# A change to a kernel

A Trainium2 kernel in Tile for eight cores. Each change is traced through the code before it is run; then its result is given, and at the end why.

## The inputs

From the reference program:

~~~python
D_MODEL = 1024
BATCH = 1
SEQ = 256
DEPTH = 1
N_META = 16
CONV_W = D_MODEL // 2
CONV_GROUPS = 8
LRU_W = D_MODEL // 2
LRU_HEADS = 8
D_MIX = CONV_W + LRU_W
D_IN = 2 * CONV_W + 2 * LRU_W
CONV_K = 31
LRU_CONV_K = 4
RG_C = 8.0
N_EXPERTS = 32
TOP_K = 4
D_EXPERT = D_MODEL
SWIGLU_ALPHA = 1.702
SWIGLU_LIMIT = 7.0
NORM_EPS = 1e-6
LN_EPS = 1e-5
kernel_name = "hymba_conformer_rglru_moe_block"
_drawn_inputs = setup_float32
def setup_float32(seed: int = 0) -> dict:
    key = jax.random.key(0)
    ks = jax.random.split(key, 24)
    f32 = jnp.float32
    L = DEPTH
    nrm = lambda k, shape, fan_in: jax.random.normal(k, shape, f32) * (fan_in ** -0.5)
    small = lambda k, shape, s=0.02: jax.random.normal(k, shape, f32) * s
    blk = LRU_W // LRU_HEADS
    u = jax.random.uniform(ks[14], (L, LRU_W), f32, 0.9, 0.999)
    a0 = u ** (1.0 / RG_C)
    lam = jnp.log(a0) - jnp.log1p(-a0)
    return {
        "x": jax.random.normal(ks[0], (BATCH, SEQ, D_MODEL), f32),
        "meta_tokens": jax.random.normal(ks[1], (N_META, D_MODEL), f32),
        "g_mix": 1.0 + small(ks[2], (L, D_MODEL)),
        "w_in": nrm(ks[3], (L, D_MODEL, D_IN), D_MODEL),
        "conv_dw_w": nrm(ks[4], (L, CONV_K, CONV_W), CONV_K),
        "conv_dw_b": small(ks[5], (L, CONV_W)),
        "conv_ln_g": 1.0 + small(ks[6], (L, CONV_W)),
        "conv_ln_b": small(ks[7], (L, CONV_W)),
        "lru_conv_w": nrm(ks[8], (L, LRU_CONV_K, LRU_W), LRU_CONV_K),
        "lru_conv_b": small(ks[9], (L, LRU_W)),
        "lru_wa": nrm(ks[10], (L, LRU_HEADS, blk, blk), blk),
        "lru_ba": small(ks[11], (L, LRU_W)),
        "lru_wx": nrm(ks[12], (L, LRU_HEADS, blk, blk), blk),
        "lru_bx": small(ks[13], (L, LRU_W)),
        "lru_lambda": lam,
        "w_out": nrm(ks[15], (L, D_MIX, D_MODEL), D_MIX),
        "g_ffn": 1.0 + small(ks[16], (L, D_MODEL)),
        "w_router": nrm(ks[17], (L, D_MODEL, N_EXPERTS), D_MODEL),
        "b_router": small(ks[18], (L, N_EXPERTS), 0.01),
        "w_gate_up": nrm(ks[19], (L, N_EXPERTS, D_MODEL, 2 * D_EXPERT), D_MODEL),
        "b_gate_up": small(ks[20], (L, N_EXPERTS, 2 * D_EXPERT)),
        "w_down": nrm(ks[21], (L, N_EXPERTS, D_EXPERT, D_MODEL), D_EXPERT),
        "b_down": small(ks[22], (L, N_EXPERTS, D_MODEL)),
        "g_final": 1.0 + small(ks[23], (D_MODEL,)),
    }
def setup_float32(seed=0):
    import zlib
    import numpy as np
    out = dict(_drawn_inputs(seed))
    spreads = {}
    factors = {'lru_ba': 14.985, 'lru_bx': 10.75, 'b_gate_up': 5.563, 'b_down': 6.398, 'g_final': 8.45}
    for name, (base, spread) in spreads.items():
        noise = np.random.default_rng([zlib.crc32(name.encode()), seed]).standard_normal(out[name].shape)
        drawn = base * np.exp(spread * noise) if base else spread * noise
        out[name] = __import__('jax').numpy.asarray(drawn.astype(out[name].dtype))
    for name, factor in factors.items():
        out[name] = (out[name] * factor).astype(out[name].dtype)
    return out
def setup_inputs():
    return {k: jnp.asarray(v).astype(jnp.bfloat16) for k, v in setup_float32(0).items()}
~~~

## The kernel

This version passes the check below.

~~~python
import concourse.bass as bass
import concourse.tile as tile
from concourse import mybir
A = ("core_a", "core_b", "hbm")
F32 = mybir.dt.float32
BF = mybir.dt.bfloat16
OP = mybir.AluOpType
AF = mybir.ActivationFunctionType
GROUPS = [list(range(8))]
T = 272
NM = 16
C = 64
FALLBACK = True
def input_shard_spec():
    return {
        "conv_dw_w": (None, None, A),
        "conv_dw_b": (None, A),
        "conv_ln_g": (None, A),
        "conv_ln_b": (None, A),
        "lru_conv_w": (None, None, A),
        "lru_conv_b": (None, A),
        "lru_wa": (None, A, None, None),
        "lru_ba": (None, A),
        "lru_wx": (None, A, None, None),
        "lru_bx": (None, A),
        "lru_lambda": (None, A),
        "w_out": (None, None, A),
        "w_router": (None, A, None),
        "w_gate_up": (None, A, None, None),
        "b_gate_up": (None, A, None),
        "w_down": (None, A, None, None),
        "b_down": (None, A, None),
    }
class K:
    pass
def kernel(tc, ins, outs):
    nc = tc.nc
    with (
        tc.sbuf_pool(name="const", bufs=1) as cp,
        tc.sbuf_pool(name="w", bufs=30) as wp,
        tc.psum_pool(name="ps", bufs=8) as pp,
    ):
        body(tc, nc, ins, outs, cp, wp, pp)
def body(tc, nc, ins, outs, cp, wp, pp):
    V, S, G, PE, SP = nc.vector, nc.scalar, nc.gpsimd, nc.tensor, nc.sync
    def sb(name, shape, dt, tag=None):
        return cp.tile(shape, dt, name=name, tag=tag or name)
    def ps(name, shape, dt=F32):
        return pp.tile(shape, dt, name=name, tag="ps")
    pid = SP.partition_id()
    pid_v = V.partition_id()
    warm = sb("warm", [128, 512], BF)
    V.memset(warm[:], 1.0)
    onesf = sb("onesf", [128, 128], F32)
    V.memset(onesf[:], 1.0)
    ones = warm[:, 0:128]
    ident = sb("ident", [128, 128], BF)
    G.affine_select(out=ident[:], in_=ones, pattern=[[-1, 128]], compare_op=OP.is_equal,
                    fill=0.0, base=0, channel_multiplier=1)
    identf = sb("identf", [128, 128], F32)
    G.affine_select(out=identf[:], in_=onesf[:], pattern=[[-1, 128]], compare_op=OP.is_equal,
                    fill=0.0, base=0, channel_multiplier=1)
    ssq = sb("ssq", [128, 3], F32)
    V.memset(ssq[:], 1.0)
    nh = sb("nh", [128, 7], F32)
    V.memset(nh[:, 0:6], -0.5)
    V.memset(nh[:, 6:7], 0.5)
    eps = sb("eps", [128, 1], F32)
    V.memset(eps[:], 1e-6)
    def warmup(n):
        wps = ps("wps", [128, 512])
        for _ in range(n):
            PE.matmul(wps[:], lhsT=ones, rhs=warm[:], start=True, stop=True)
    warmup(7)
    xm = sb("xm", [NM, 1024], BF)
    xt = sb("xt", [128, 2, 1024], BF, "t4a")
    x0 = ins["x"][0]
    for i in range(2):
        SP.dma_start(out=xt[:, i, :], in_=x0[i * 128:(i + 1) * 128, :])
    gro = sb("gro", [16, 128], BF)
    SP.dma_start(out=xm[:], in_=ins["meta_tokens"][:, :])
    SP.dma_start(out=gro[0:8, :], in_=ins["g_mix"][0].rearrange("(k p) -> k p", p=128))
    win = sb("win", [128, 8, 2, 128], BF, "t4b")
    w_in = ins["w_in"][0]
    for half, lo, base in ((0, 0, 0), (1, 0, 512), (0, 64, 1024), (1, 64, 1536)):
        SP.dma_start(
            out=win[:, :, half, lo:lo + 64],
            in_=w_in[:, bass.ds(pid * 64 + base, 64)].rearrange("(k p) c -> p k c", p=128),
        )
    wgu = ins["w_gate_up"][0]
    wdn = ins["w_down"][0]
    wt = {}
    flight = []
    def stream(key, src, shape=(128, 2048), view=None):
        t = wp.tile([128, 2048], BF, name="w", tag="w")
        dst = t[:] if view is None else view(t)
        bi = SP.dma_start(out=dst, in_=src)
        if len(flight) >= 3:
            tc.add_manual_dep(bi.ins, flight[-3].ins.name,
                              mybir.DependencyInfo(mybir.DependencyClass.Sync, mybir.DependencyReason.DATA),
                              reason="bounded weight queue")
        flight.append(bi)
        wt[key] = t
    def gu(e, k):
        stream(("g", e, k), wgu[e, k * 128:(k + 1) * 128, :])
    for k in range(2):
        gu(0, k)
    NR = 42
    vr = sb("vr", [NR, 128], BF)
    idx = {}
    r = 0
    for n in ("conv_dw_b", "conv_ln_g", "conv_ln_b", "lru_conv_b", "lru_ba", "lru_bx", "lru_lambda"):
        idx[n] = r
        G.dma_start(out=vr[r:r + 1, 0:64], in_=ins[n][0:1, :])
        r += 1
    cw = r
    SP.dma_start(out=vr[r:r + 31, 0:64], in_=ins["conv_dw_w"][0])
    lw = r + 31
    SP.dma_start(out=vr[lw:lw + 4, 0:64], in_=ins["lru_conv_w"][0])
    r = lw + 4
    gu(0, 2)
    wax = sb("wax", [128, 2, 64], BF)
    for q, n in enumerate(("lru_wa", "lru_wx")):
        SP.dma_start(out=wax[64:128, q, :], in_=ins[n][0, 0])
    wo = sb("wo", [128, 8, 128], BF)
    for hh in range(2):
        SP.dma_start(
            out=wo[hh * 64:hh * 64 + 64, :, :],
            in_=ins["w_out"][0, hh * 512:(hh + 1) * 512, :].rearrange("(r p) c -> p r c", p=64),
        )
    for k in range(3, 6):
        gu(0, k)
    for e in range(4):
        for k in range(8):
            if (e, k) >= (0, 6):
                gu(e, k)
    for b in range(4):
        for e in range(4):
            src = wdn[e, :, b * 256:(b + 1) * 256].rearrange("(f p) n -> p f n", p=128)
            if (b, e) == (3, 3):
                for h in range(2):
                    stream(("d", e, b, h), src[:, 4 * h:4 * h + 4, :],
                           view=lambda t: t[:, 0:1024].rearrange("p (f n) -> p f n", f=4))
            else:
                stream(("d", e, b), src, view=lambda t: t[:].rearrange("p (f n) -> p f n", f=8))
    gmp = ps("gmp", [128, 8])
    PE.matmul(gmp[:], lhsT=gro[0:8, :], rhs=ident[0:8, 0:8], start=True, stop=True)
    gmf = sb("gmf", [128, 8], F32)
    V.tensor_copy(gmf[:], gmp[:])
    junk = sb("junk", [128, 1024], BF)
    for i in range(2):
        S.activation(junk[:], xt[:, i, :], AF.Square, accum_out=ssq[:, i:i + 1])
    xmj = sb("xmj", [NM, 1024], BF, "dg")
    V.scalar_tensor_tensor(out=xmj[:], in0=xm[:], scalar=1.0, in1=xm[:], op0=OP.mult, op1=OP.mult, accum_out=ssq[0:NM, 2:3])
    rst = sb("rst", [128, 3], F32)
    V.tensor_scalar(out=rst[:], in0=ssq[:], scalar1=1.0 / 1024, scalar2=1e-6, op0=OP.mult, op1=OP.add)
    G.tensor_tensor(out=rst[:], in0=rst[:], in1=nh[:, 0:3], op=OP.pow)
    gmp = ps("gmp", [128, 8])
    PE.matmul(gmp[:], lhsT=gro[0:8, :], rhs=ident[0:8, 0:8], start=True, stop=True)
    gmf = sb("gmf", [128, 8], F32)
    V.tensor_copy(gmf[:], gmp[:])
    junk = sb("junk", [128, 1024], BF)
    for i in range(2):
        S.activation(junk[:], xt[:, i, :], AF.Square, accum_out=ssq[:, i:i + 1])
    xmj = sb("xmj", [NM, 1024], BF, "dg")
    V.scalar_tensor_tensor(out=xmj[:], in0=xm[:], scalar=1.0, in1=xm[:], op0=OP.mult, op1=OP.mult, accum_out=ssq[0:NM, 2:3])
    rst = sb("rst", [128, 3], F32)
    V.tensor_scalar(out=rst[:], in0=ssq[:], scalar1=1.0 / 1024, scalar2=1e-6, op0=OP.mult, op1=OP.add)
    G.tensor_tensor(out=rst[:], in0=rst[:], in1=nh[:, 0:3], op=OP.pow)
    G.dma_start(out=gro[8:16, :], in_=ins["g_ffn"][0].rearrange("(k p) -> k p", p=128))
    wr = sb("wr", [128, 32], BF)
    G.dma_start(out=wr[:], in_=ins["w_router"][0])
    brt = sb("brt", [1, 32], BF)
    G.dma_start(out=brt[:], in_=ins["b_router"][0:1, :])
    bgu = sb("bgu", [8, 4, 256], BF)
    G.dma_start(out=bgu[:], in_=ins["b_gate_up"][0].rearrange("e (t n) -> t e n", t=8))
    bd = sb("bd", [4, 1024], BF)
    G.dma_start(out=bd[:], in_=ins["b_down"][0])
    gfin = sb("gfin", [128, 256], BF)
    gv = ins["g_final"][:].rearrange("(b n) -> b n", b=4)
    for b in range(4):
        G.dma_start(out=gfin[b * 32:(b + 1) * 32, :], in_=gv[b:b + 1, :].to_broadcast([32, 256]))
    trif = sb("trif", [128, 128], F32, "tf")
    G.affine_select(out=trif[:], in_=onesf[:], pattern=[[1, 128]], compare_op=OP.is_gt,
                    fill=0.0, base=0, channel_multiplier=-1)
    tri = sb("tri", [128, 128], BF)
    G.tensor_copy(tri[:], trif[:])
    blk = sb("blk", [128, 128], F32)
    id32 = sb("id32", [128, 32], F32)
    G.tensor_copy(id32[0:32, :], identf[0:32, 0:32])
    for u in range(1, 4):
        G.tensor_copy(id32[u * 32:u * 32 + 32, :], identf[u * 32:u * 32 + 32, u * 32:u * 32 + 32])
    G.tensor_copy(blk[:].rearrange("p (u v) -> p u v", u=4), id32[:].unsqueeze(1).to_broadcast([128, 4, 32]))
    d8f = sb("d8f", [8, 8, C], F32, "tf")
    G.memset(d8f[:], 1.0)
    G.affine_select(out=d8f[:], in_=d8f[:], pattern=[[-1, 8], [0, C]], compare_op=OP.is_equal,
                    fill=0.0, base=0, channel_multiplier=1)
    d8 = sb("d8", [8, 8 * C], BF)
    G.tensor_copy(d8[:], d8f[:].rearrange("p a b -> p (a b)"))
    iot = sb("iot", [128, C], BF)
    G.iota(iot[:], pattern=[[1, C]], base=0, channel_multiplier=0, allow_small_or_imprecise_dtypes=True)
    zw = sb("zw", [128, 256], BF)
    G.memset(zw[:], 0.0)
    zf = sb("zf", [128, 16], F32)
    V.tensor_reduce(out=zf[:], in_=identf[:].rearrange("p (u v) -> p v u", v=16), axis=mybir.AxisListType.X, op=OP.add)
    V.tensor_copy(zw[:, 128:144], zf[:])
    e0 = sb("e0", [128, 8], F32)
    G.memset(e0[:], 0.0)
    G.memset(e0[:, 0:1], 1.0)
    xhl = sb("xhl", [128, 2, 8, T], BF, "t8")
    xh, xl = xhl[:, 0, :, :], xhl[:, 1, :, :]
    pz = [ps("pz0", [128, T]), ps("pz1", [128, T])]
    def zstep(k):
        for q, xx in enumerate((xh, xl)):
            for h in (1, 0):
                PE.matmul(pz[h][:], lhsT=win[:, k, h, :], rhs=xx[:, k, :], start=(k == 0 and q == 0), stop=(k == 7 and q == 1))
    for k in range(8):
        tp = ps("tp", [128, T], BF)
        PE.transpose(tp[:, 0:NM], xm[:, k * 128:(k + 1) * 128], ident[0:NM, 0:NM])
        for i in range(2):
            PE.transpose(tp[:, NM + i * 128:NM + (i + 1) * 128], xt[:, i, k * 128:(k + 1) * 128], ident[:])
        S.activation(xh[:, k, :], tp[:], AF.Copy, scale=gmf[:, k:k + 1])
        V.scalar_tensor_tensor(out=xl[:, k, :], in0=tp[:], scalar=gmf[:, k:k + 1], in1=xh[:, k, :],
                               op0=OP.mult, op1=OP.subtract)
        if k >= 3:
            zstep(k - 3)
    V.tensor_copy(vr[:, 64:128], vr[:, 0:64])
    pvp = ps("pvp", [128, NR])
    NRR = r
    PE.matmul(pvp[:, 0:NRR], lhsT=vr[0:NRR, :], rhs=ident[0:NRR, 0:NRR], start=True, stop=True)
    pv = sb("pv", [128, NR], F32)
    V.tensor_copy(pv[:, 0:NRR], pvp[:, 0:NRR])
    def col(n, lo, hi):
        return pv[lo:hi, idx[n]:idx[n] + 1]
    identh = sb("identh", [128, 64], F32)
    V.tensor_scalar(out=identh[0:64, :], in0=identf[0:64, 0:64], scalar1=0.5, scalar2=None, op0=OP.mult)
    V.tensor_scalar(out=identh[64:128, :], in0=identf[64:128, 64:128], scalar1=0.5, scalar2=None, op0=OP.mult)
    dg = sb("dg", [128, 31, 64], BF)
    G.tensor_tensor(
        out=dg[:],
        in0=identh[:].unsqueeze(1).to_broadcast([128, 31, 64]),
        in1=pv[:, cw:cw + 31].unsqueeze(2).to_broadcast([128, 31, 64]),
        op=OP.mult,
    )
    H = slice(64, 128)
    sm = sb("sm", [128, 16], F32)
    lam = col("lru_lambda", 64, 128)
    S.activation(sm[H, 0:1], lam, AF.Abs)
    S.activation(sm[H, 1:2], sm[H, 0:1], AF.Exp, scale=-1.0)
    G.tensor_scalar(out=sm[H, 2:3], in0=sm[H, 1:2], scalar1=1.0, scalar2=None, op0=OP.add)
    S.activation(sm[H, 3:4], sm[H, 2:3], AF.Ln)
    G.tensor_scalar(out=sm[H, 4:5], in0=sm[H, 2:3], scalar1=1.0, scalar2=None, op0=OP.subtract)
    G.tensor_scalar(out=sm[H, 5:6], in0=sm[H, 4:5], scalar1=1e-30, scalar2=None, op0=OP.max)
    V.reciprocal(sm[H, 5:6], sm[H, 5:6])
    G.tensor_tensor(out=sm[H, 5:6], in0=sm[H, 5:6], in1=sm[H, 1:2], op=OP.mult)
    G.tensor_tensor(out=sm[H, 5:6], in0=sm[H, 5:6], in1=sm[H, 3:4], op=OP.mult)
    G.tensor_scalar(out=sm[H, 6:7], in0=sm[H, 4:5], scalar1=0.0, scalar2=None, op0=OP.is_equal)
    G.tensor_tensor(out=sm[H, 6:7], in0=sm[H, 6:7], in1=sm[H, 1:2], op=OP.mult)
    G.tensor_tensor(out=sm[H, 5:6], in0=sm[H, 5:6], in1=sm[H, 6:7], op=OP.add)
    G.tensor_scalar(out=sm[H, 7:8], in0=lam, scalar1=-1.0, scalar2=0.0, op0=OP.mult, op1=OP.max)
    G.tensor_tensor(out=sm[H, 5:6], in0=sm[H, 5:6], in1=sm[H, 7:8], op=OP.add)
    G.tensor_scalar(out=sm[H, 8:9], in0=sm[H, 5:6], scalar1=-4.0, scalar2=None, op0=OP.mult)
    G.tensor_scalar(out=sm[H, 9:10], in0=sm[H, 5:6], scalar1=4.0, scalar2=None, op0=OP.mult)
    G.tensor_scalar(out=sm[H, 10:11], in0=col("lru_ba", 64, 128), scalar1=0.5, scalar2=None, op0=OP.mult)
    G.tensor_scalar(out=sm[H, 11:12], in0=col("lru_bx", 64, 128), scalar1=0.5, scalar2=None, op0=OP.mult)
    Lo = slice(0, 64)
    G.tensor_scalar(out=sm[Lo, 12:13], in0=col("conv_ln_g", 0, 64), scalar1=0.5, scalar2=None, op0=OP.mult)
    G.tensor_scalar(out=sm[Lo, 13:14], in0=col("conv_ln_b", 0, 64), scalar1=0.5, scalar2=None, op0=OP.mult)
    rbp = ps("rbp", [128, T])
    dr = sb("dr", [128, 3, 128], F32)
    for i in range(3):
        n = 128 if i < 2 else NM
        V.tensor_scalar(out=dr[0:n, i, 0:n], in0=identf[0:n, 0:n], scalar1=rst[0:n, i:i + 1], scalar2=None, op0=OP.mult)
        dst = rbp[:, NM + i * 128:NM + (i + 1) * 128] if i < 2 else rbp[:, 0:NM]
        PE.matmul(dst, lhsT=onesf[0:n, :], rhs=dr[0:n, i, 0:n], start=True, stop=True)
    rb = sb("rb", [128, T], F32)
    V.tensor_copy(rb[:], rbp[:])
    for k in range(5, 8):
        zstep(k)
    za = sb("za", [128, 3 + T], F32)
    G.memset(za[:, 0:3], 0.0)
    zb = sb("zb", [128, T], F32)
    V.tensor_tensor(out=zb[:], in0=pz[1][:], in1=rb[:], op=OP.mult)
    V.tensor_tensor(out=za[:, 3:], in0=pz[0][:], in1=rb[:], op=OP.mult)
    th = sb("th", [64, T], F32)
    S.activation(th[:], zb[Lo, :], AF.Tanh, scale=0.5)
    uc = sb("uc", [64, T], F32)
    V.scalar_tensor_tensor(out=uc[:], in0=th[:], scalar=1.0, in1=za[Lo, 3:], op0=OP.add, op1=OP.mult)
    uhl = sb("uhl", [128, 14 + T], BF)
    G.memset(uhl[:, 0:14], 0.0)
    V.tensor_copy(uhl[Lo, 14:], uc[:])
    V.tensor_tensor(out=uhl[H, 14:], in0=uc[:], in1=uhl[Lo, 14:], op=OP.subtract)
    cv = [ps("cv0", [128, 64]), ps("cv1", [128, 64])]
    for i in range(2):
        PE.matmul(cv[i][:], lhsT=ones[0:1, :], rhs=vr[0:1, 0:64], start=True, stop=False)
        for j in range(31):
            PE.matmul(cv[i][:], lhsT=uhl[:, 128 * i + j:128 * i + j + 128], rhs=dg[:, j, :], start=False, stop=(j == 30))
    st = sb("st", [128, 2, 6], F32)
    for i in range(2):
        V.bn_stats(st[:, i, :], cv[i][:])
    sta = sb("sta", [128, 8, 12], F32)
    with tc.collective(replica_groups=GROUPS, shared_outs=[sta[:]], sems=1) as cc:
        inc = cc.remote_dma_broadcast_einops(sta[:], st[:].rearrange("p a b -> p (a b)"), remote_sem=cc.sems[0], repeat="R p f -> S p R f")
        cc.wait_inc(cc.sems[0], inc, acquire=[sta[:]])
    is0 = sb("is0", [128, 1], F32)
    V.tensor_copy(is0[:], e0[:, bass.ds(pid_v, 1)])
    gfp = ps("gfp", [128, 16])
    PE.matmul(gfp[:], lhsT=gro[:], rhs=ident[0:16, 0:16], start=True, stop=True)
    gff = sb("gff", [128, 8], F32)
    V.tensor_copy(gff[:], gfp[:, 8:16])
    V.tensor_copy(sm[:, 14:15], gff[:, bass.ds(pid_v, 1)])
    wrg = sb("wrg", [128, 32], F32)
    V.tensor_scalar(out=wrg[:], in0=wr[:], scalar1=sm[:, 14:15], scalar2=None, op0=OP.mult)
    bdb = sb("bdb", [128, 2, 1024], BF)
    for pr in range(2):
        for b in range(2):
            bp = ps("bp", [128, 512])
            PE.matmul(bp[:], lhsT=d8[0:4, pr * 128:(pr + 1) * 128], rhs=bd[:, b * 512:(b + 1) * 512], start=True, stop=True)
            S.activation(bdb[:, pr, b * 512:(b + 1) * 512], bp[:], AF.Copy)
    brp = ps("brp", [128, 32])
    PE.matmul(brp[:], lhsT=ones[0:1, :], rhs=brt[:], start=True, stop=True)
    brb = sb("brb", [128, 32], F32)
    V.tensor_copy(brb[:], brp[:])
    xs = sb("xs", [128, 2, 128], BF)
    V.tensor_copy(xs[:], xt[:, :, bass.ds(pid_v * 128, 128)])
    g1 = sb("g1", [128, T], F32)
    S.activation(g1[H, :], zb[H, :], AF.Square)
    V.tensor_scalar(out=g1[H, :], in0=g1[H, :], scalar1=0.044715, scalar2=1.0, op0=OP.mult, op1=OP.add)
    V.tensor_tensor(out=g1[H, :], in0=g1[H, :], in1=zb[H, :], op=OP.mult)
    S.activation(g1[H, :], g1[H, :], AF.Tanh, scale=0.7978845608028654)
    V.scalar_tensor_tensor(out=g1[H, :], in0=g1[H, :], scalar=1.0, in1=zb[H, :], op0=OP.add, op1=OP.mult)
    lf = sb("lf", [128, T], F32)
    V.tensor_scalar(out=lf[H, :], in0=za[H, 0:T], scalar1=pv[H, lw:lw + 1], scalar2=col("lru_conv_b", 64, 128), op0=OP.mult, op1=OP.add)
    for j in range(1, 4):
        V.scalar_tensor_tensor(out=lf[H, :], in0=za[H, j:j + T], scalar=pv[H, lw + j:lw + j + 1], in1=lf[H, :], op0=OP.mult, op1=OP.add)
    lhl = sb("lhl", [128, 2, T], BF)
    V.tensor_copy(lhl[H, 0, :], lf[H, :])
    V.tensor_tensor(out=lhl[H, 1, :], in0=lf[H, :], in1=lhl[H, 0, :], op=OP.subtract)
    pg = [ps("pg0", [128, T]), ps("pg1", [128, T])]
    for q in range(2):
        for v in range(2):
            PE.matmul(pg[q][H, :], lhsT=wax[H, q, :], rhs=lhl[H, v, :], start=(v == 0), stop=(v == 1))
    tr_ = sb("tr_", [128, T], F32, "th")
    ti_ = sb("ti_", [128, T], F32, "uc")
    S.activation(tr_[H, :], pg[0][H, :], AF.Tanh, scale=0.5, bias=sm[H, 10:11])
    S.activation(ti_[H, :], pg[1][H, :], AF.Tanh, scale=0.5, bias=sm[H, 11:12])
    aa = sb("aa", [128, T], F32, "rb")
    S.activation(aa[H, :], tr_[H, :], AF.Exp, scale=sm[H, 8:9], bias=sm[H, 8:9])
    tl = sb("tl", [128, T], F32)
    S.activation(tl[H, :], tr_[H, :], AF.Tanh, scale=sm[H, 9:10], bias=sm[H, 9:10])
    a2 = sb("a2", [128, T], F32)
    V.tensor_tensor(out=a2[H, :], in0=aa[H, :], in1=aa[H, :], op=OP.mult)
    V.scalar_tensor_tensor(out=a2[H, :], in0=a2[H, :], scalar=1.0, in1=tl[H, :], op0=OP.add, op1=OP.mult)
    S.activation(a2[H, :], a2[H, :], AF.Sqrt)
    G.memset(a2[H, 0:1], 1.0)
    V.scalar_tensor_tensor(out=ti_[H, :], in0=ti_[H, :], scalar=1.0, in1=lf[H, :], op0=OP.add, op1=OP.mult)
    V.tensor_tensor(out=ti_[H, :], in0=ti_[H, :], in1=a2[H, :], op=OP.mult)
    hs = sb("hs", [128, T], F32, "za")
    V.tensor_tensor_scan(hs[H, :], aa[H, :], ti_[H, :], initial=0.0, op0=OP.mult, op1=OP.add)
    mix = sb("mix", [128, 2, 256], BF)
    V.scalar_tensor_tensor(out=hs[H, NM:], in0=hs[H, NM:], scalar=0.25, in1=g1[H, NM:], op0=OP.mult, op1=OP.mult)
    V.tensor_copy(mix[H, 0, :], hs[H, NM:])
    V.tensor_tensor(out=mix[H, 1, :], in0=hs[H, NM:], in1=mix[H, 0, :], op=OP.subtract)
    mv = sb("mv", [128, 2, 2], F32)
    lr = sb("lr", [128, 2], F32)
    for i in range(2):
        V.bn_aggr(mv[:, i, :], sta[:, :, i * 6:(i + 1) * 6])
    V.tensor_scalar(out=lr[:], in0=mv[:, :, 1], scalar1=1e-5, scalar2=None, op0=OP.add)
    G.tensor_tensor(out=lr[:], in0=lr[:], in1=nh[:, 0:2], op=OP.pow)
    xn = sb("xn", [128, 2, 64], F32)
    xnp = ps("xnp", [64, 256])
    for i in range(2):
        V.tensor_scalar(out=xn[:, i, :], in0=cv[i][:], scalar1=mv[:, i, 0:1], scalar2=lr[:, i:i + 1], op0=OP.subtract, op1=OP.mult)
        PE.transpose(xnp[:, i * 128:(i + 1) * 128], xn[:, i, :], identf[:])
    st_ = sb("st_", [64, 256], F32)
    sv_ = sb("sv_", [64, 256], F32)
    S.activation(st_[:], xnp[:], AF.Tanh, scale=sm[Lo, 12:13], bias=sm[Lo, 13:14])
    V.tensor_scalar(out=sv_[:], in0=xnp[:], scalar1=sm[Lo, 12:13], scalar2=sm[Lo, 13:14], op0=OP.mult, op1=OP.add)
    V.scalar_tensor_tensor(out=sv_[:], in0=st_[:], scalar=1.0, in1=sv_[:], op0=OP.add, op1=OP.mult)
    V.tensor_copy(mix[Lo, 0, :], sv_[:])
    V.tensor_tensor(out=mix[Lo, 1, :], in0=sv_[:], in1=mix[Lo, 0, :], op=OP.subtract)
    ev = sb("ev", [128, 8, 512], BF, "t8")
    with tc.collective(replica_groups=GROUPS, shared_outs=[ev[:]], sems=1) as cc:
        inc = cc.remote_dma_broadcast_einops(ev[:], mix[:].rearrange("p a b -> p (a b)"), remote_sem=cc.sems[0], repeat="R p f -> S p R f")
        cc.wait_inc(cc.sems[0], inc, acquire=[ev[:]])
    warmup(11)
    hTp = ps("hTp", [128, 256])
    for i in range(2):
        PE.matmul(hTp[:, i * 128:(i + 1) * 128], lhsT=xs[:, i, :], rhs=ident[:], start=(i == 0), stop=False, skip_group_check=True)
    for r in range(8):
        for q in range(2):
            PE.matmul(hTp[:], lhsT=wo[:, r, :], rhs=ev[:, r, q * 256:(q + 1) * 256], start=False, stop=(r == 7 and q == 1), skip_group_check=True)
    hT = sb("hT", [128, 2, 128], F32)
    hTv = hTp[:].rearrange("p (S i a) -> p i S a", i=2, a=16)
    S.activation(hT[:, 0, :].rearrange("p (S a) -> p S a", a=16), hTv[:, 0], AF.Copy)
    V.tensor_copy(hT[:, 1, :].rearrange("p (S a) -> p S a", a=16), hTv[:, 1])
    pk = sb("pk", [128, 66], F32)
    hb = sb("hb", [128, 256], BF)
    lgp = ps("lgp", [128, 64])
    for i in range(2):
        hp = ps("hp", [128, 128])
        PE.transpose(hp[:], hT[:, i, :], identf[:])
        S.activation(junk[:, 0:128], hp[:], AF.Square, accum_out=pk[:, 64 + i:65 + i])
        V.tensor_copy(hb[:, i * 128:(i + 1) * 128], hp[:])
    for i in range(2):
        PE.matmul(lgp[:, i * 32:(i + 1) * 32], lhsT=hT[:, i, :], rhs=wrg[:], start=True, stop=True)
    V.tensor_copy(pk[:, 0:64], lgp[:])
    epk = sb("epk", [128, 8, 66], F32, "xm")
    hall = sb("hall", [128, 8, 256], BF, "t4b")
    with tc.collective(replica_groups=GROUPS, shared_outs=[epk[:], hall[:]], sems=2) as cc:
        inc0 = cc.remote_dma_broadcast_einops(epk[:], pk[:], remote_sem=cc.sems[0], repeat="R p f -> S p R f")
        inc1 = cc.remote_dma_broadcast_einops(hall[:], hb[:], remote_sem=cc.sems[1], repeat="R p f -> S p R f")
        cc.wait_inc(cc.sems[0], inc0, acquire=[epk[:]])
        lgs = sb("lgs", [128, 2], F32)
        V.tensor_reduce(out=lgs[:], in_=epk[:, :, 64:66].rearrange("p r f -> p f r"), axis=mybir.AxisListType.X, op=OP.add)
        rr = sb("rr", [128, 2], F32)
        V.tensor_scalar(out=rr[:], in0=lgs[:], scalar1=1.0 / 1024, scalar2=1e-6, op0=OP.mult, op1=OP.add)
        G.tensor_tensor(out=rr[:], in0=rr[:], in1=nh[:, 0:2], op=OP.pow)
        cc.wait_inc(cc.sems[1], inc1, acquire=[hall[:]])
    lg = sb("lg", [128, 64], F32)
    V.tensor_reduce(out=lg[:], in_=epk[:, :, 0:64].rearrange("p r f -> p f r"), axis=mybir.AxisListType.X, op=OP.add)
    m8 = sb("m8", [128, 2, 8], F32)
    rm = sb("rm", [128, 2, 32], F32)
    ex = sb("ex", [128, 2, 32], F32)
    gt = sb("gt", [128, 2, 32], F32)
    gs = sb("gs", [128, 2], F32)
    nm = sb("nm", [128, 2], F32)
    for i in range(2):
        L = lg[:, i * 32:(i + 1) * 32]
        V.scalar_tensor_tensor(out=L, in0=L, scalar=rr[:, i:i + 1], in1=brb[:], op0=OP.mult, op1=OP.add)
        V.max(m8[:, i, :], L)
        V.tensor_scalar(out=nm[:, i:i + 1], in0=m8[:, i, 0:1], scalar1=-1.0, scalar2=None, op0=OP.mult)
        S.activation(ex[:, i, :], L, AF.Exp, bias=nm[:, i:i + 1])
        V.memset(m8[:, i, 4:8], 3.0e38)
        V.match_replace(out=rm[:, i, :], in_to_replace=m8[:, i, :], in_values=L, imm_value=-3.0e38)
        V.tensor_tensor(out=rm[:, i, :], in0=rm[:, i, :], in1=L, op=OP.not_equal)
        V.tensor_tensor(out=ex[:, i, :], in0=ex[:, i, :], in1=rm[:, i, :], op=OP.mult)
        V.tensor_reduce(out=gs[:, i:i + 1], in_=ex[:, i, :], axis=mybir.AxisListType.X, op=OP.add)
    V.reciprocal(gs[:], gs[:])
    msk = sb("msk", [128, 2, 4], BF)
    gat = sb("gat", [128, 2, 4], F32)
    for i in range(2):
        V.tensor_copy(msk[:, i, :], rm[:, i, bass.ds(pid_v * 4, 4)])
        V.tensor_scalar(out=gat[:, i, :], in0=ex[:, i, bass.ds(pid_v * 4, 4)], scalar1=gs[:, i:i + 1], scalar2=None, op0=OP.mult)
    posp = ps("posp", [128, 8])
    PE.matmul(posp[:, 0:4], lhsT=tri[:], rhs=msk[:, 0, :], start=True, stop=True, skip_group_check=True)
    PE.matmul(posp[:, 4:8], lhsT=ones[:], rhs=msk[:, 0, :], start=True, stop=False, skip_group_check=True)
    PE.matmul(posp[:, 4:8], lhsT=tri[:], rhs=msk[:, 1, :], start=False, stop=True, skip_group_check=True)
    pos = sb("pos", [128, 8], BF)
    posf = sb("posf", [128, 8], F32)
    V.tensor_scalar(out=posf[:], in0=msk[:].rearrange("p a b -> p (a b)"), scalar1=-1000.0, scalar2=1000.0, op0=OP.mult, op1=OP.add)
    V.tensor_tensor(out=pos[:], in0=posf[:], in1=posp[:], op=OP.add)
    eq = sb("eq", [128, 2, 4 * C], BF)
    sel = sb("sel", [128, 2, 4 * C], BF)
    sg = sb("sg", [128, 2, 4 * C], BF)
    for i in range(2):
        V.tensor_tensor(out=eq[:, i, :].rearrange("p (e s) -> p e s", e=4), in0=iot[:].unsqueeze(1).to_broadcast([128, 4, C]),
                        in1=pos[:, i * 4:i * 4 + 4].unsqueeze(2).to_broadcast([128, 4, C]), op=OP.is_equal)
        V.tensor_scalar(out=sel[:, i, :], in0=eq[:, i, :], scalar1=rr[:, i:i + 1], scalar2=None, op0=OP.mult)
    xg = sb("xg", [128, 8, 4 * C], BF, "t4a")
    for k in range(8):
        gp = ps("gp", [128, 4 * C])
        for i in range(2):
            PE.matmul(gp[:], lhsT=hall[:, k, i * 128:(i + 1) * 128], rhs=sel[:, i, :], start=(i == 0), stop=(i == 1))
        if k % 2:
            S.activation(xg[:, k, :], gp[:], AF.Copy, scale=gff[:, k:k + 1])
        else:
            V.tensor_scalar(out=xg[:, k, :], in0=gp[:], scalar1=gff[:, k:k + 1], scalar2=None, op0=OP.mult)
    gat_b = sb("gat_b", [128, 2, 4], BF)
    V.tensor_copy(gat_b[:], gat[:])
    for i in range(2):
        G.tensor_tensor(out=sg[:, i, :].rearrange("p (e s) -> p e s", e=4), in0=eq[:, i, :].rearrange("p (e s) -> p e s", e=4),
                        in1=gat_b[:, i, :].unsqueeze(2).to_broadcast([128, 4, C]), op=OP.mult)
    sgT = sb("sgT", [128, 2, 256], BF)
    for pr in range(2):
        for i in range(2):
            tp2 = ps("tp2", [128, 128], BF)
            PE.transpose(tp2[:], sg[:, i, pr * 128:(pr + 1) * 128], ident[:])
            S.activation(sgT[:, pr, i * 128:(i + 1) * 128], tp2[:], AF.Copy)
    hbase = sb("hbase", [128, 8, 256], BF, "t8")
    G.tensor_scalar(out=hbase[:], in0=hall[:], scalar1=is0[:], scalar2=None, op0=OP.mult)
    act = [sb(f"act{e}", [128, 8 * C], BF) for e in range(4)]
    for e in range(4):
        pgl = [ps("pgl", [128, 8 * C]), ps("pln", [128, 8 * C])]
        for q in range(2):
            PE.matmul(pgl[q][:], lhsT=bgu[:, e, :].rearrange("t (f two) -> t f two", two=2)[:, :, q], rhs=d8[:], start=True, stop=False, skip_group_check=True)
        for k in range(8):
            w = wt["g", e, k][:].rearrange("p (t f two) -> p t f two", t=8, two=2)
            for q in range(2):
                for t in range(8):
                    PE.matmul(pgl[q][:, t * C:(t + 1) * C], lhsT=w[:, t, :, q], rhs=xg[:, k, e * C:(e + 1) * C],
                              start=False, stop=(k == 7), skip_group_check=True)
        gg = cp.tile([128, 8 * C], BF, name="gg", tag="gg", bufs=2)
        ll = cp.tile([128, 8 * C], BF, name="ll", tag="ll", bufs=2)
        tt = cp.tile([128, 8 * C], BF, name="tt", tag="tt", bufs=2)
        V.tensor_scalar(out=gg[:], in0=pgl[0][:], scalar1=7.0, scalar2=0.5, op0=OP.min, op1=OP.mult)
        S.activation(tt[:], gg[:], AF.Tanh, scale=1.702)
        V.tensor_scalar(out=ll[:], in0=pgl[1][:], scalar1=7.0, scalar2=-7.0, op0=OP.min, op1=OP.max)
        V.scalar_tensor_tensor(out=gg[:], in0=ll[:], scalar=1.0, in1=gg[:], op0=OP.add, op1=OP.mult)
        V.scalar_tensor_tensor(out=act[e][:], in0=tt[:], scalar=1.0, in1=gg[:], op0=OP.add, op1=OP.mult)
    S.activation(sm[:, 15:16], act[3][:, 0:1], AF.Abs)
    S.activation(sm[:, 15:16], sm[:, 15:16], AF.Sqrt)
    NB = 4
    W = 1024 // NB
    rcv = sb("rcv", [128, NB, 2, W], BF, "dg")
    fin = sb("fin", [128, 8, W], BF, "t4a")
    ob = sb("ob", [128, W], BF)
    with tc.collective(replica_groups=GROUPS, shared_outs=[rcv[:], fin[:]], sems=NB + 1) as cc:
        for b in range(NB):
            yb = cp.tile([128, 2, W], BF, name="yb", tag="yb", bufs=NB)
            y = [ps("y0", [128, W]), ps("y1", [128, W])]
            last = b == NB - 1
            hres = [hbase[:, 2 * b:2 * b + 2, i * 128:(i + 1) * 128] for i in range(2)]
            if last:
                for i in range(2):
                    PE.matmul(y[i][:], lhsT=ident[:], rhs=hres[i], start=True, stop=False)
            for pr in range(2):
                dp = ps("dp", [128, W])
                order = [(f, u) for u in range(2) for f in range(8)] if last and pr == 1 else [(f, u) for f in range(8) for u in range(2)]
                for f, u in order:
                    e = 2 * pr + u
                    if ("d", e, b) in wt:
                        w = wt["d", e, b][:, f * W:(f + 1) * W]
                    else:
                        w = wt["d", e, b, f // 4][:, (f % 4) * W:(f % 4 + 1) * W]
                    PE.matmul(dp[u * 64:u * 64 + 64, :], lhsT=act[e][:, f * C:(f + 1) * C], rhs=w, start=(f == 0), stop=(f == 7))
                od = cp.tile([128, W], BF, name="od", tag="od", bufs=2)
                V.tensor_tensor(out=od[:], in0=dp[:], in1=bdb[:, pr, b * W:(b + 1) * W], op=OP.add)
                for i in range(2):
                    PE.matmul(y[i][:], lhsT=sgT[:, pr, i * 128:(i + 1) * 128], rhs=od[:], start=(pr == 0 and not last), stop=(pr == 1))
            if last:
                V.tensor_copy(yb[:, 0, :], y[0][:])
                S.activation(yb[:, 1, :], y[1][:], AF.Copy)
            else:
                for i in range(2):
                    V.tensor_tensor(out=yb[:, i, :].rearrange("p (u c) -> p u c", u=2), in0=y[i][:].rearrange("p (u c) -> p u c", u=2), in1=hres[i], op=OP.add)
            inc = cc.remote_dma_broadcast_einops(rcv[:, b], yb[:], remote_sem=cc.sems[b], rearrange="R (S a) i n -> S (R a) i n", sizes={"a": 16})
            cc.wait_inc(cc.sems[b], inc, acquire=[rcv[:, b]])
        yr = ps("yr", [128, W])
        for b in range(NB):
            for i in range(2):
                o = 128 - (b * 32 + i * 16)
                PE.matmul(yr[:], lhsT=zw[:, o:o + 128], rhs=rcv[:, b, i, :], start=(b == 0 and i == 0), stop=(b == NB - 1 and i == 1))
        fs = sb("fs", [128, 1], F32)
        S.activation(junk[:, 0:W], yr[:], AF.Square, accum_out=fs[:])
        fp = ps("fp", [128, 1])
        PE.matmul(fp[:], lhsT=blk[:], rhs=fs[:], start=True, stop=True)
        fr = sb("fr", [128, 1], F32)
        S.activation(fr[:], fp[:], AF.Sqrt, scale=1.0 / 1024, bias=eps[:])
        V.reciprocal(fr[:], fr[:])
        V.scalar_tensor_tensor(out=ob[:], in0=yr[:], scalar=fr[:], in1=gfin[:], op0=OP.mult, op1=OP.mult)
        inc = cc.remote_dma_broadcast_einops(fin[:], ob[:], remote_sem=cc.sems[NB], repeat="R p f -> S p R f")
        cc.wait_inc(cc.sems[NB], inc, acquire=[fin[:]])
    o = outs[0][0].rearrange("(S q) (b n) -> b q S n", S=8, b=NB)
    for b in range(NB):
        (SP if b % 2 else S).dma_start(out=o[b], in_=fin[b * 32:(b + 1) * 32, :, :])
~~~

## The check

Each version is built for the chip and then run in the instruction-level simulator with its race detector on. The run must end, and the outputs must be finite and agree with the reference within bounds. A version can fail by a data race, a semaphore race, a deadlock, NaN or inf, wrong values, a read of memory that it has not written, or a refusal by the build. The simulator fills memory that was never written with NaN and refuses most reads of bytes that still belong to an earlier tile. Tile gives a tile its slot at its first write; tiles of one tag take their slots in the order in which the code first writes them, while other ready work may be reordered; a deadlock over slots is found when the kernel is built. The race detector takes semaphore waits and drains, with what follows from them, as order. Queue order serves between TensorE's matmuls and transposes, except in the row-tile case below; on another engine it does not order a compute instruction's write after an earlier compute instruction's read, whatever the distance. It also counts as data races, when nothing orders them, two engines on one PSUM bank and 32-partition quadrant, reads included; two matmuls from different row tiles of one tiling mode into one bank and quadrant; and two Pool instructions in which different Q7 cores both read or both write the same 16 partitions, the cores being counted from each operand's start partition. A wait on an engine's compute instruction covers its earlier compute instructions. Most reads of SBUF or PSUM bytes last written under another tensor's name are refused, padding included.

## Change 1, to the kernel above

~~~diff
--- before.py
+++ after.py
@@ -50,7 +50,8 @@
     pid = SP.partition_id()
     pid_v = V.partition_id()
     warm = sb("warm", [128, 512], BF)
-    V.memset(warm[:], 1.0)
+    V.memset(warm[:, 0:128], 1.0)
+    V.memset(warm[:, 128:512], 1.0)
     onesf = sb("onesf", [128, 128], F32)
     V.memset(onesf[:], 1.0)
     ones = warm[:, 0:128]
@@ -67,11 +68,16 @@
     V.memset(nh[:, 6:7], 0.5)
     eps = sb("eps", [128, 1], F32)
     V.memset(eps[:], 1e-6)
+    sm = sb("sm", [128, 18], F32)
+    V.memset(sm[:, 16:17], 0.0)
+    S.activation(sm[:, 17:18], sm[:, 16:17], AF.Tanh)
     def warmup(n):
         wps = ps("wps", [128, 512])
         for _ in range(n):
             PE.matmul(wps[:], lhsT=ones, rhs=warm[:], start=True, stop=True)
-    warmup(7)
+    lamb = sb("lamb", [128, 1], BF)
+    G.dma_start(out=lamb[64:128, :], in_=ins["lru_lambda"][0:1, :].rearrange("a c -> c a"))
+    warmup(6)
     xm = sb("xm", [NM, 1024], BF)
     xt = sb("xt", [128, 2, 1024], BF, "t4a")
     x0 = ins["x"][0]
@@ -103,13 +109,11 @@
         wt[key] = t
     def gu(e, k):
         stream(("g", e, k), wgu[e, k * 128:(k + 1) * 128, :])
-    for k in range(2):
-        gu(0, k)
     NR = 42
     vr = sb("vr", [NR, 128], BF)
     idx = {}
     r = 0
-    for n in ("conv_dw_b", "conv_ln_g", "conv_ln_b", "lru_conv_b", "lru_ba", "lru_bx", "lru_lambda"):
+    for n in ("conv_dw_b", "conv_ln_g", "conv_ln_b", "lru_conv_b", "lru_ba", "lru_bx"):
         idx[n] = r
         G.dma_start(out=vr[r:r + 1, 0:64], in_=ins[n][0:1, :])
         r += 1
@@ -118,7 +122,8 @@
     lw = r + 31
     SP.dma_start(out=vr[lw:lw + 4, 0:64], in_=ins["lru_conv_w"][0])
     r = lw + 4
-    gu(0, 2)
+    for k in range(3):
+        gu(0, k)
     wax = sb("wax", [128, 2, 64], BF)
     for q, n in enumerate(("lru_wa", "lru_wx")):
         SP.dma_start(out=wax[64:128, q, :], in_=ins[n][0, 0])
@@ -147,23 +152,30 @@
     PE.matmul(gmp[:], lhsT=gro[0:8, :], rhs=ident[0:8, 0:8], start=True, stop=True)
     gmf = sb("gmf", [128, 8], F32)
     V.tensor_copy(gmf[:], gmp[:])
+    H = slice(64, 128)
+    lam = sm[H, 16:17]
+    V.tensor_copy(lam, lamb[H, :])
+    S.activation(sm[H, 0:1], lam, AF.Abs)
+    S.activation(sm[H, 1:2], sm[H, 0:1], AF.Exp, scale=-1.0)
+    G.tensor_scalar(out=sm[H, 2:3], in0=sm[H, 1:2], scalar1=1.0, scalar2=None, op0=OP.add)
+    S.activation(sm[H, 3:4], sm[H, 2:3], AF.Ln)
+    G.tensor_scalar(out=sm[H, 4:5], in0=sm[H, 2:3], scalar1=1.0, scalar2=None, op0=OP.subtract)
+    G.tensor_scalar(out=sm[H, 5:6], in0=sm[H, 4:5], scalar1=1e-30, scalar2=None, op0=OP.max)
+    V.reciprocal(sm[H, 5:6], sm[H, 5:6])
+    G.tensor_tensor(out=sm[H, 5:6], in0=sm[H, 5:6], in1=sm[H, 1:2], op=OP.mult)
+    G.tensor_tensor(out=sm[H, 5:6], in0=sm[H, 5:6], in1=sm[H, 3:4], op=OP.mult)
+    G.tensor_scalar(out=sm[H, 6:7], in0=sm[H, 4:5], scalar1=0.0, scalar2=None, op0=OP.is_equal)
+    G.tensor_tensor(out=sm[H, 6:7], in0=sm[H, 6:7], in1=sm[H, 1:2], op=OP.mult)
+    G.tensor_tensor(out=sm[H, 5:6], in0=sm[H, 5:6], in1=sm[H, 6:7], op=OP.add)
+    G.tensor_scalar(out=sm[H, 7:8], in0=lam, scalar1=-1.0, scalar2=0.0, op0=OP.mult, op1=OP.max)
+    G.tensor_tensor(out=sm[H, 5:6], in0=sm[H, 5:6], in1=sm[H, 7:8], op=OP.add)
+    G.tensor_scalar(out=sm[H, 8:9], in0=sm[H, 5:6], scalar1=-4.0, scalar2=None, op0=OP.mult)
+    G.tensor_scalar(out=sm[H, 9:10], in0=sm[H, 5:6], scalar1=4.0, scalar2=None, op0=OP.mult)
     junk = sb("junk", [128, 1024], BF)
-    for i in range(2):
-        S.activation(junk[:], xt[:, i, :], AF.Square, accum_out=ssq[:, i:i + 1])
-    xmj = sb("xmj", [NM, 1024], BF, "dg")
-    V.scalar_tensor_tensor(out=xmj[:], in0=xm[:], scalar=1.0, in1=xm[:], op0=OP.mult, op1=OP.mult, accum_out=ssq[0:NM, 2:3])
-    rst = sb("rst", [128, 3], F32)
-    V.tensor_scalar(out=rst[:], in0=ssq[:], scalar1=1.0 / 1024, scalar2=1e-6, op0=OP.mult, op1=OP.add)
-    G.tensor_tensor(out=rst[:], in0=rst[:], in1=nh[:, 0:3], op=OP.pow)
-    gmp = ps("gmp", [128, 8])
-    PE.matmul(gmp[:], lhsT=gro[0:8, :], rhs=ident[0:8, 0:8], start=True, stop=True)
-    gmf = sb("gmf", [128, 8], F32)
-    V.tensor_copy(gmf[:], gmp[:])
-    junk = sb("junk", [128, 1024], BF)
-    for i in range(2):
-        S.activation(junk[:], xt[:, i, :], AF.Square, accum_out=ssq[:, i:i + 1])
-    xmj = sb("xmj", [NM, 1024], BF, "dg")
-    V.scalar_tensor_tensor(out=xmj[:], in0=xm[:], scalar=1.0, in1=xm[:], op0=OP.mult, op1=OP.mult, accum_out=ssq[0:NM, 2:3])
+    xmj = sb("xmj", [128, 1024], BF, "dg")
+    V.scalar_tensor_tensor(out=xmj[:], in0=xt[:, 0, :], scalar=1.0, in1=xt[:, 0, :], op0=OP.mult, op1=OP.mult, accum_out=ssq[:, 0:1])
+    S.activation(junk[:], xt[:, 1, :], AF.Square, accum_out=ssq[:, 1:2])
+    V.scalar_tensor_tensor(out=xmj[0:NM, :], in0=xm[:], scalar=1.0, in1=xm[:], op0=OP.mult, op1=OP.mult, accum_out=ssq[0:NM, 2:3])
     rst = sb("rst", [128, 3], F32)
     V.tensor_scalar(out=rst[:], in0=ssq[:], scalar1=1.0 / 1024, scalar2=1e-6, op0=OP.mult, op1=OP.add)
     G.tensor_tensor(out=rst[:], in0=rst[:], in1=nh[:, 0:3], op=OP.pow)
@@ -242,25 +254,6 @@
         in1=pv[:, cw:cw + 31].unsqueeze(2).to_broadcast([128, 31, 64]),
         op=OP.mult,
     )
-    H = slice(64, 128)
-    sm = sb("sm", [128, 16], F32)
-    lam = col("lru_lambda", 64, 128)
-    S.activation(sm[H, 0:1], lam, AF.Abs)
-    S.activation(sm[H, 1:2], sm[H, 0:1], AF.Exp, scale=-1.0)
-    G.tensor_scalar(out=sm[H, 2:3], in0=sm[H, 1:2], scalar1=1.0, scalar2=None, op0=OP.add)
-    S.activation(sm[H, 3:4], sm[H, 2:3], AF.Ln)
-    G.tensor_scalar(out=sm[H, 4:5], in0=sm[H, 2:3], scalar1=1.0, scalar2=None, op0=OP.subtract)
-    G.tensor_scalar(out=sm[H, 5:6], in0=sm[H, 4:5], scalar1=1e-30, scalar2=None, op0=OP.max)
-    V.reciprocal(sm[H, 5:6], sm[H, 5:6])
-    G.tensor_tensor(out=sm[H, 5:6], in0=sm[H, 5:6], in1=sm[H, 1:2], op=OP.mult)
-    G.tensor_tensor(out=sm[H, 5:6], in0=sm[H, 5:6], in1=sm[H, 3:4], op=OP.mult)
-    G.tensor_scalar(out=sm[H, 6:7], in0=sm[H, 4:5], scalar1=0.0, scalar2=None, op0=OP.is_equal)
-    G.tensor_tensor(out=sm[H, 6:7], in0=sm[H, 6:7], in1=sm[H, 1:2], op=OP.mult)
-    G.tensor_tensor(out=sm[H, 5:6], in0=sm[H, 5:6], in1=sm[H, 6:7], op=OP.add)
-    G.tensor_scalar(out=sm[H, 7:8], in0=lam, scalar1=-1.0, scalar2=0.0, op0=OP.mult, op1=OP.max)
-    G.tensor_tensor(out=sm[H, 5:6], in0=sm[H, 5:6], in1=sm[H, 7:8], op=OP.add)
-    G.tensor_scalar(out=sm[H, 8:9], in0=sm[H, 5:6], scalar1=-4.0, scalar2=None, op0=OP.mult)
-    G.tensor_scalar(out=sm[H, 9:10], in0=sm[H, 5:6], scalar1=4.0, scalar2=None, op0=OP.mult)
     G.tensor_scalar(out=sm[H, 10:11], in0=col("lru_ba", 64, 128), scalar1=0.5, scalar2=None, op0=OP.mult)
     G.tensor_scalar(out=sm[H, 11:12], in0=col("lru_bx", 64, 128), scalar1=0.5, scalar2=None, op0=OP.mult)
     Lo = slice(0, 64)
@@ -302,27 +295,6 @@
     with tc.collective(replica_groups=GROUPS, shared_outs=[sta[:]], sems=1) as cc:
         inc = cc.remote_dma_broadcast_einops(sta[:], st[:].rearrange("p a b -> p (a b)"), remote_sem=cc.sems[0], repeat="R p f -> S p R f")
         cc.wait_inc(cc.sems[0], inc, acquire=[sta[:]])
-    is0 = sb("is0", [128, 1], F32)
-    V.tensor_copy(is0[:], e0[:, bass.ds(pid_v, 1)])
-    gfp = ps("gfp", [128, 16])
-    PE.matmul(gfp[:], lhsT=gro[:], rhs=ident[0:16, 0:16], start=True, stop=True)
-    gff = sb("gff", [128, 8], F32)
-    V.tensor_copy(gff[:], gfp[:, 8:16])
-    V.tensor_copy(sm[:, 14:15], gff[:, bass.ds(pid_v, 1)])
-    wrg = sb("wrg", [128, 32], F32)
-    V.tensor_scalar(out=wrg[:], in0=wr[:], scalar1=sm[:, 14:15], scalar2=None, op0=OP.mult)
-    bdb = sb("bdb", [128, 2, 1024], BF)
-    for pr in range(2):
-        for b in range(2):
-            bp = ps("bp", [128, 512])
-            PE.matmul(bp[:], lhsT=d8[0:4, pr * 128:(pr + 1) * 128], rhs=bd[:, b * 512:(b + 1) * 512], start=True, stop=True)
-            S.activation(bdb[:, pr, b * 512:(b + 1) * 512], bp[:], AF.Copy)
-    brp = ps("brp", [128, 32])
-    PE.matmul(brp[:], lhsT=ones[0:1, :], rhs=brt[:], start=True, stop=True)
-    brb = sb("brb", [128, 32], F32)
-    V.tensor_copy(brb[:], brp[:])
-    xs = sb("xs", [128, 2, 128], BF)
-    V.tensor_copy(xs[:], xt[:, :, bass.ds(pid_v * 128, 128)])
     g1 = sb("g1", [128, T], F32)
     S.activation(g1[H, :], zb[H, :], AF.Square)
     V.tensor_scalar(out=g1[H, :], in0=g1[H, :], scalar1=0.044715, scalar2=1.0, op0=OP.mult, op1=OP.add)
@@ -353,14 +325,6 @@
     V.scalar_tensor_tensor(out=a2[H, :], in0=a2[H, :], scalar=1.0, in1=tl[H, :], op0=OP.add, op1=OP.mult)
     S.activation(a2[H, :], a2[H, :], AF.Sqrt)
     G.memset(a2[H, 0:1], 1.0)
-    V.scalar_tensor_tensor(out=ti_[H, :], in0=ti_[H, :], scalar=1.0, in1=lf[H, :], op0=OP.add, op1=OP.mult)
-    V.tensor_tensor(out=ti_[H, :], in0=ti_[H, :], in1=a2[H, :], op=OP.mult)
-    hs = sb("hs", [128, T], F32, "za")
-    V.tensor_tensor_scan(hs[H, :], aa[H, :], ti_[H, :], initial=0.0, op0=OP.mult, op1=OP.add)
-    mix = sb("mix", [128, 2, 256], BF)
-    V.scalar_tensor_tensor(out=hs[H, NM:], in0=hs[H, NM:], scalar=0.25, in1=g1[H, NM:], op0=OP.mult, op1=OP.mult)
-    V.tensor_copy(mix[H, 0, :], hs[H, NM:])
-    V.tensor_tensor(out=mix[H, 1, :], in0=hs[H, NM:], in1=mix[H, 0, :], op=OP.subtract)
     mv = sb("mv", [128, 2, 2], F32)
     lr = sb("lr", [128, 2], F32)
     for i in range(2):
@@ -372,6 +336,7 @@
     for i in range(2):
         V.tensor_scalar(out=xn[:, i, :], in0=cv[i][:], scalar1=mv[:, i, 0:1], scalar2=lr[:, i:i + 1], op0=OP.subtract, op1=OP.mult)
         PE.transpose(xnp[:, i * 128:(i + 1) * 128], xn[:, i, :], identf[:])
+    mix = sb("mix", [128, 2, 256], BF)
     st_ = sb("st_", [64, 256], F32)
     sv_ = sb("sv_", [64, 256], F32)
     S.activation(st_[:], xnp[:], AF.Tanh, scale=sm[Lo, 12:13], bias=sm[Lo, 13:14])
@@ -379,10 +344,38 @@
     V.scalar_tensor_tensor(out=sv_[:], in0=st_[:], scalar=1.0, in1=sv_[:], op0=OP.add, op1=OP.mult)
     V.tensor_copy(mix[Lo, 0, :], sv_[:])
     V.tensor_tensor(out=mix[Lo, 1, :], in0=sv_[:], in1=mix[Lo, 0, :], op=OP.subtract)
+    V.scalar_tensor_tensor(out=ti_[H, :], in0=ti_[H, :], scalar=1.0, in1=lf[H, :], op0=OP.add, op1=OP.mult)
+    V.tensor_tensor(out=ti_[H, :], in0=ti_[H, :], in1=a2[H, :], op=OP.mult)
+    hs = sb("hs", [128, T], F32, "za")
+    V.tensor_tensor_scan(hs[H, :], aa[H, :], ti_[H, :], initial=0.0, op0=OP.mult, op1=OP.add)
+    V.scalar_tensor_tensor(out=hs[H, NM:], in0=hs[H, NM:], scalar=0.25, in1=g1[H, NM:], op0=OP.mult, op1=OP.mult)
+    V.tensor_copy(mix[H, 0, :], hs[H, NM:])
+    V.tensor_tensor(out=mix[H, 1, :], in0=hs[H, NM:], in1=mix[H, 0, :], op=OP.subtract)
     ev = sb("ev", [128, 8, 512], BF, "t8")
     with tc.collective(replica_groups=GROUPS, shared_outs=[ev[:]], sems=1) as cc:
         inc = cc.remote_dma_broadcast_einops(ev[:], mix[:].rearrange("p a b -> p (a b)"), remote_sem=cc.sems[0], repeat="R p f -> S p R f")
         cc.wait_inc(cc.sems[0], inc, acquire=[ev[:]])
+    is0 = sb("is0", [128, 1], F32)
+    V.tensor_copy(is0[:], e0[:, bass.ds(pid_v, 1)])
+    gfp = ps("gfp", [128, 16])
+    PE.matmul(gfp[:], lhsT=gro[:], rhs=ident[0:16, 0:16], start=True, stop=True)
+    gff = sb("gff", [128, 8], F32)
+    V.tensor_copy(gff[:], gfp[:, 8:16])
+    V.tensor_copy(sm[:, 14:15], gff[:, bass.ds(pid_v, 1)])
+    wrg = sb("wrg", [128, 32], F32)
+    V.tensor_scalar(out=wrg[:], in0=wr[:], scalar1=sm[:, 14:15], scalar2=None, op0=OP.mult)
+    bdb = sb("bdb", [128, 2, 1024], BF)
+    for pr in range(2):
+        for b in range(2):
+            bp = ps("bp", [128, 512])
+            PE.matmul(bp[:], lhsT=d8[0:4, pr * 128:(pr + 1) * 128], rhs=bd[:, b * 512:(b + 1) * 512], start=True, stop=True)
+            S.activation(bdb[:, pr, b * 512:(b + 1) * 512], bp[:], AF.Copy)
+    brp = ps("brp", [128, 32])
+    PE.matmul(brp[:], lhsT=ones[0:1, :], rhs=brt[:], start=True, stop=True)
+    brb = sb("brb", [128, 32], F32)
+    V.tensor_copy(brb[:], brp[:])
+    xs = sb("xs", [128, 2, 128], BF)
+    V.tensor_copy(xs[:], xt[:, :, bass.ds(pid_v * 128, 128)])
     warmup(11)
     hTp = ps("hTp", [128, 256])
     for i in range(2):
~~~

### Trace

1. Hunks in diff order.
- `warm` memset is split into columns 0:128 and 128:512.
- `sm` becomes [128, 18] and is created early; column 16 is zeroed and a Tanh writes column 17. `lamb` [128, 1] is loaded on partitions 64:128 by a GpSimd DMA. `warmup(7)` becomes `warmup(6)`.
- `gu(0, 0)` and `gu(0, 1)` move below the `vr` loads and join `gu(0, 2)`.
- `"lru_lambda"` leaves the `vr` name list, so `cw`, `lw` and `r` shift.
- The softplus chain on `sm[H, ...]` moves up and reads `lam = sm[H, 16:17]`.
- The doubled norm block is reduced to one; `xmj` becomes [128, 1024], and VectorE takes the square of `xt[:, 0, :]`.
- The old `sm`/`lam` block is removed.
- The block from `is0` to `xs` moves below the `ev` collective (PSUM tag "ps").
- The scan and the H half of `mix` move below the Lo half.

2. `warm`: `ones = warm[:, 0:128]` lies wholly in the first memset, and `rhs=warm[:]` spans both. 128 + 384 = 512 columns, so every byte is written, and Tile tracks both writers as dependencies of the matmul.

3. `sm` early use: `V.memset(sm[:, 16:17], 0.0)` covers 128 partitions, the Tanh reads only that column, and it writes 17, in range for width 18. Then `V.tensor_copy(lam, lamb[H, :])` overwrites column 16 on 64:128, a write after the Tanh's read on another engine, ordered by Tile's semaphores.

4. `lamb`: the source is the core's [1, 64] shard turned to [64, 1], and the destination is partitions 64:128. Only `lamb[H, :]` is read, so its unwritten rows 0:64 are never touched. A bf16 column copied into F32 by VectorE is legal in SBUF. Closed by the slice `H = slice(64, 128)`, defined before its first use.

5. Softplus chain: columns 0 to 9 are each written before being read: 0, 1, 2, 3, 4, 5, 6, 7, 8, 9 in the same order as before. All its operands sit in SBUF, so GpSimd is legal, as the Trainium skill's PSUM page bars it only from PSUM. The later writes of columns 10 to 13 and 14 go to the same `sm`, and no second `sm` is created. No operand of the chain needs `pv` any more.

6. Norm block: `ssq` is set to 1.0 over [128, 3] first. VectorE accumulates column 0, ScalarE column 1, and VectorE 16 rows of column 2. Rows 16:128 of column 2 keep 1.0, so the power of `rst` is finite. `xmj` under tag "dg" is 2048 bytes per partition against 3968 for `dg`, so the slot size does not grow. `xmj[0:NM, :]` rewrites bytes the first VectorE op wrote; that write-after-write is tracked. `gmf` and `gmp` remain once.

7. Weight stream: the order of the keys is still (0,0), (0,1), (0,2), (0,3) and so on, and `flight[-3]` exists whenever three have been queued. Each `gu` precedes its use, and the list of 32 + 17 tiles under "w" keeps its order. No new slot cycle appears.

8. `vr` indices, counted by hand. Before: seven names fill rows 0 to 6, `cw` = 7, `conv_dw_w` fills 7 to 37, `lw` = 38, `lru_conv_w` fills 38 to 41, `r` = 42 = `NR`. After: six names fill rows 0 to 5, `cw` = 6, `conv_dw_w` fills 6 to 36, `lw` = 37, `lru_conv_w` fills 37 to 40, `r` = 41. `NR = 42` is unchanged, and `vr = sb("vr", [NR, 128], BF)` still has row 41.

9. Who writes row 41 of `vr`, columns 0:64? The only writers of those columns are the DMAs counted above, the last being `vr[lw:lw + 4, 0:64]`, which is `vr[37:41]`. Row 41 has none, and there is no memset of `vr`.

10. Who reads it? `V.tensor_copy(vr[:, 64:128], vr[:, 0:64])` takes all partitions of the tile, 0 to 41. First partition 0: written by the `conv_dw_b` DMA. Middle partition 20: `conv_dw_w`. Last partition 41: 64 bf16 values nobody wrote. The tag "vr" has one tile, so those bytes carry no earlier value under that name either.

11. Does the limit `NRR` guard it? `PE.matmul(pvp[:, 0:NRR], lhsT=vr[0:NRR, :], ...)` uses 41 rows, and `pv[:, 0:NRR]` 41 columns, so the unwritten row does not reach `pv`. Taps `pv[:, cw:cw + 31]` are columns 6 to 36 and `pv[H, lw + j]` are 37 to 40, all consistent. The guard applies to the matmul only; the copy comes earlier and is not limited. The unwritten read thus happens on every schedule.

12. Moved block: `xs` reads `xt` before `xg` takes tag "t4a" in code order; `gro[8:16]` is loaded by `G.dma_start` long before `gfp`. `wrg`, `brb`, `gff`, `is0` and `bdb` are all written before their readers (`lgp`, the router, `xg`, `hbase`, the down stage). PSUM tiles `gfp`, `bp`, `brp` are each evacuated promptly, so eight slots suffice.

13. `mix` and `hs`: `mix` is created before the Lo writes, and both halves are complete before the broadcast. `hs` reuses tag "za" after the last readers of `za` (`uc`, `lf`), which come earlier in code. `ti_`, `lf`, `a2` and `g1` live in their own slots until then.

14. Weighing: no race, slot cycle or illegal operand was found. The one fault is certain: the 42-partition copy of `vr` reads row 41, which lost its writer when `lru_lambda` left the list. Its value would be NaN filler, but it stays outside the matmul, so the failure is expected as a read of never-written memory rather than a bad output.

Verdict before the run: it reads memory that it has not written, or goes out of bounds (chance of passing: 5 in 100).

### Result

The version read memory that it had not written, or went out of bounds.

~~~text
concourse.bass_interp.WorkerFailure: Worker process crashed during simulation: 1 (exit code 1), 2 (exit code 1), 3 (exit code 1), 4 (exit code 1), 5 (exit code 1), 6 (exit code 1), 7 (exit code 1), 8 (exit code 1)
Worker 1 raised RuntimeError: Attempt to read data for sbuf tensor vr_147 (id: 19) accessed memory that's partially uninitialized
(The other workers' errors are in this exception's `raised`, and on stderr.)
~~~

## Trying a fix

Steps 8 to 10 found it: vr_147 in the message is `vr`, whose row 41 lost its writer when `r` fell to 41 with `NR = 42` kept, and the copy of columns 0:64 reads it. `NR = 41` makes tile, copy and loads agree.

~~~diff
--- before.py
+++ after.py
@@ -110,5 +110,5 @@
     def gu(e, k):
         stream(("g", e, k), wgu[e, k * 128:(k + 1) * 128, :])
-    NR = 42
+    NR = 41
     vr = sb("vr", [NR, 128], BF)
     idx = {}
~~~

Six names, 31 taps and 4 taps fill rows 0 to 40, exactly the 41 rows that `vr` now has, so the copy reads only loaded bytes. `pvp` and `pv` shrink to 41 columns, and the highest column used is `lw + 3` = 40. The remaining risk is a second fault in the moved chain or block, which the early stop would have hidden; slot order and dependencies there look sound. Chance of passing: 91 in 100.

The patched version passed the check.

The run confirms that 41 rows remove the refused read and that no second fault stood behind it in the simulator; the patched version was not run on a chip. The patch cures the fault, adds no order and gives up no part of the change. Bounding the copy of `vr` to its first `r` rows would mend it too. The moved hunks passed together; none was tested alone.

## Why change 1 failed

The rule comes from the check: a copy's read of memory that was never written fails, even where no result depends on the value. Before the change nothing but an equality protected the full-height copy: seven names made `r` 42, the same as `NR`. The bound `NRR` limits the matmul on `vr` and not the copy before it.

On a chip the copy would only move stale bytes into row 41, columns 64:128. Each partition is its own lane on VectorE, and no later line reads row 41, so by the code only the checker objects; not run on a chip.

The trace in hindsight. The forecast before the first run was right, by the true cause. Steps 8 to 11 decided it, and they hold. The count in step 7 holds too: the gate/up tiles are 4 × 8 = 32, and the down tiles are 15 plus two halves, 17. The step does not mention that `wp` has `bufs=30`, fewer than 49, but the order of the tiles is unchanged. The first result settles the read of row 41; the moved blocks of steps 12 and 13 are cleared, under the check, by the patched version.

To carry over. When an entry is removed from a list that packs rows into one tile, recount the rows written against the tile's declared height, and check every access that takes the full height, such as a copy with `[:]`.
